# A change to a kernel

A Trainium2 kernel in raw Bass. Each change is traced through the code before it is run; then its result is given, and at the end why.

## The inputs

From the reference program:

~~~python
D_MODEL = 1024
BATCH = 1
SEQ = 256
DEPTH = 1
HEAD_DIM = 64
SB_HEADS = 8
SB_WIDTH = SB_HEADS * HEAD_DIM
RG_BLOCKS = 4
RG_BLOCK_DIM = 64
RG_WIDTH = RG_BLOCKS * RG_BLOCK_DIM
CA_HEADS = 4
CA_WIDTH = CA_HEADS * HEAD_DIM
D_MIX = SB_WIDTH + RG_WIDTH + CA_WIDTH
D_IN = 3 * SB_WIDTH + 2 * RG_WIDTH + CA_WIDTH
IN_SPLITS = (SB_WIDTH, 2 * SB_WIDTH, 3 * SB_WIDTH, 3 * SB_WIDTH + RG_WIDTH, 3 * SB_WIDTH + 2 * RG_WIDTH)
MEM_LEN = 256
CONV_WIDTH = 4
LRU_C = 8.0
SB_BLOCK = 128
N_EXPERTS = 64
TOP_K = 8
N_GROUPS = 8
TOPK_GROUPS = 4
D_EXPERT = 256
D_SHARED = 256
ROUTED_SCALE = 2.5
RMS_EPS = 1e-6
kernel_name = 'hybrid_stickbreak_rglru_memxattn_moe'
_drawn_inputs = setup_inputs
def setup_inputs(seed: int = 0) -> dict:
    key = jax.random.key(seed)
    ks = jax.random.split(key, 28)
    f = jnp.float32
    L = DEPTH
    def nrm(k, shape, fan_in):
        return jax.random.normal(k, shape, f) * fan_in ** -0.5
    def gain(k, shape):
        return 1.0 + 0.02 * jax.random.normal(k, shape, f)
    def small(k, shape):
        return 0.02 * jax.random.normal(k, shape, f)
    u = jax.random.uniform(ks[11], (L, RG_WIDTH), f, 0.9, 0.999)
    a0 = u ** (1.0 / LRU_C)
    lru_lambda = jnp.log(a0) - jnp.log1p(-a0)
    return {
        'x': jax.random.normal(ks[0], (BATCH, SEQ, D_MODEL), f),
        'mem': jax.random.normal(ks[1], (BATCH, MEM_LEN, D_MODEL), f),
        'norm_mix_g': gain(ks[2], (L, D_MODEL)),
        'norm_mem_g': gain(ks[3], (L, D_MODEL)),
        'w_in': nrm(ks[4], (L, D_MODEL, D_IN), D_MODEL),
        'conv_w': nrm(ks[5], (L, CONV_WIDTH, RG_WIDTH), CONV_WIDTH),
        'conv_b': small(ks[6], (L, RG_WIDTH)),
        'w_rgate': nrm(ks[7], (L, RG_BLOCKS, RG_BLOCK_DIM, RG_BLOCK_DIM), RG_BLOCK_DIM),
        'b_rgate': small(ks[8], (L, RG_WIDTH)),
        'w_igate': nrm(ks[9], (L, RG_BLOCKS, RG_BLOCK_DIM, RG_BLOCK_DIM), RG_BLOCK_DIM),
        'b_igate': small(ks[10], (L, RG_WIDTH)),
        'lru_lambda': lru_lambda,
        'w_mem_kv': nrm(ks[12], (L, D_MODEL, 2 * CA_WIDTH), D_MODEL),
        'q_norm_g': gain(ks[13], (L, HEAD_DIM)),
        'k_norm_g': gain(ks[14], (L, HEAD_DIM)),
        'g_out_sb': gain(ks[15], (L, SB_WIDTH)),
        'g_out_rg': gain(ks[16], (L, RG_WIDTH)),
        'g_out_ca': gain(ks[17], (L, CA_WIDTH)),
        'w_out': nrm(ks[18], (L, D_MIX, D_MODEL), D_MIX),
        'norm_ffn_g': gain(ks[19], (L, D_MODEL)),
        'w_router': nrm(ks[20], (L, D_MODEL, N_EXPERTS), D_MODEL),
        'router_bias': 0.01 * jax.random.normal(ks[21], (L, N_EXPERTS), f),
        'w_gate_e': nrm(ks[22], (L, N_EXPERTS, D_MODEL, D_EXPERT), D_MODEL),
        'w_up_e': nrm(ks[23], (L, N_EXPERTS, D_MODEL, D_EXPERT), D_MODEL),
        'w_down_e': nrm(ks[24], (L, N_EXPERTS, D_EXPERT, D_MODEL), D_EXPERT),
        'w_gate_sh': nrm(ks[25], (L, D_MODEL, D_SHARED), D_MODEL),
        'w_up_sh': nrm(ks[26], (L, D_MODEL, D_SHARED), D_MODEL),
        'w_down_sh': nrm(ks[27], (L, D_SHARED, D_MODEL), D_SHARED),
    }
def setup_inputs(seed=0):
    import zlib
    import numpy as np
    out = dict(_drawn_inputs(seed))
    spreads = {}
    factors = {'b_rgate': 3.591, 'b_igate': 2.779}
    for name, (base, spread) in spreads.items():
        noise = np.random.default_rng([zlib.crc32(name.encode()), seed]).standard_normal(out[name].shape)
        drawn = base * np.exp(spread * noise) if base else spread * noise
        out[name] = __import__('jax').numpy.asarray(drawn.astype(out[name].dtype))
    for name, factor in factors.items():
        out[name] = (out[name] * factor).astype(out[name].dtype)
    return out
~~~

## The kernel

This version passes the check below. Parts that the changes do not touch are left out, as marked.

~~~python
import concourse.bass as bass
from concourse import mybir
from contextlib import ExitStack
def hybrid_decoder_layer(
    nc: bass.Bass,
    x, mem, norm_mix_g, norm_mem_g, w_in, conv_w, conv_b, w_rgate, b_rgate, w_igate, b_igate, lru_lambda,
    w_mem_kv, q_norm_g, k_norm_g, g_out_sb, g_out_rg, g_out_ca, w_out, norm_ffn_g, w_router, router_bias,
    w_gate_e, w_up_e, w_down_e, w_gate_sh, w_up_sh, w_down_sh, out,
):
    F32, F32R, BF16, I32 = mybir.dt.float32, mybir.dt.float32r, mybir.dt.bfloat16, mybir.dt.int32
    ALU = mybir.AluOpType
    ACT = mybir.ActivationFunctionType
    AX = mybir.AxisListType
    P = 128
    _, SEQ, D = x.shape
    NT = SEQ // P
    KD = D // P
# ... lines 18 to 20 left out
    NE, GROUPS, DE = w_router.shape[2], 8, w_gate_e.shape[3]
    EG = NE // GROUPS
    KH = DE // P
# ... lines 24 to 28 left out
    RING = 4
    KB = 1024
# ... lines 31 to 33 left out
    o_R = o_A + 32 * KB
    o_V = o_R + 24 * KB
    o_O = o_V + 16 * KB
    def at(name, offset, shape, dt=F32):
        return nc.alloc_sbuf_tensor_at(name, shape, dt, offset=offset)
# ... lines 39 to 48 left out
    ring_gu = [at(f"ring_gu{s}", o_ring + 24 * KB * s, [P, 2, KD, DE]) for s in range(RING)]
    ring_d = [at(f"ring_d{s}", o_ring + 24 * KB * s + 16 * KB, [P, KH, D]) for s in range(RING)]
    xn = at("xn", o_ring, [P, NT, D])
    memn = at("memn", o_ring + 8 * KB, [P, NT, D])
    x_in = at("x_in", o_ring + 24 * KB, [P, NT, D])
# ... lines 54 to 65 left out
    mem_in = at("mem_in", o_ring + 88 * KB, [P, NT, D])
    wA = [at(f"wA{g}", o_A + 8 * KB * g, [P, KD, 256]) for g in range(4)]
    wo = at("wo", o_A, [P, KD, D])
    xg = [at(f"xg{b}", o_A + 16 * KB * b, [P, KD, 512]) for b in range(2)]
    s_sg = at("s_sg", o_A + 24 * KB, [P, NT, DE])
    s_h = at("s_h", o_A + 26 * KB, [P, NT, KH, P])
    s_hT = at("s_hT", o_A + 28 * KB, [P, KH, SEQ])
    wR = [at(f"wR{g}", o_R + 8 * KB * g, [P, KD, 256]) for g in range(3)]
    r = Space(o_R)
    rg_r = r("rg_r", [P, 2, SEQ])
    rg_i = r("rg_i", [P, 2, SEQ])
    rg_a = r("rg_a", [P, 2, SEQ])
# ... lines 78 to 83 stand in the diff
    yhi = at("yhi", o_R + 16 * KB, [P, D], F32R)
    ylo = at("ylo", o_R + 20 * KB, [P, D], F32R)
    wV = at("wV", o_V, [P, KD, SB])
    wV_lo = at("wV_lo", o_V, [P, KD, SB], F32R)
    r = Space(o_ring)
    NZ = 3 * P
    beta = [r(f"beta{b}", [P, NZ]) for b in range(2)]
    keep = [r(f"keep{b}", [P, NZ]) for b in range(2)]
    rest = [r(f"rest{b}", [P, NZ + 2]) for b in range(2)]
    wT = [r(f"wT{b}", [P, NZ]) for b in range(2)]
    ca_p = [at(f"ca_p{b}", o_V + 2 * KB * b, [P, NT, SEQ]) for b in range(2)]
    ca_pT = [at(f"ca_pT{b}", o_V + 4 * KB + 2 * KB * b, [P, 2, SEQ]) for b in range(2)]
# ... lines 96 to 107 left out
    x1 = at("x1", o_O, [P, NT, D])
    ov_xg = at("ov_xg", o_O + 8 * KB, [P, KD, P])
    g_ffn = at("g_ffn", o_O + 12 * KB + 2080 + 2 * KB, [P, D])
# ... lines 111 to 124 left out
    e_h = rt("e_h", [P, KH, P])
    e_sg = rt("e_sg", [P, DE])
    e_hT = rt("e_hT", [P, KH, P])
# ... lines 128 to 130 left out
    ov_h = rt("ov_h", [P, KH, P])
    ident = r("ident", [P, P])
# ... lines 133 to 144 left out
    stat = r("stat", [P, 16])
    gslot = r("gslot", [P, 2])
    ov_gslot = r("ov_gslot", [P, 1])
    lam = r("lam", [P, 8, 2])
    mx = r("mx", [P, 2, 4])
    ca_rs = r("ca_rs", [P, 2, NT, CA_HEADS])
    g_rs = r("g_rs", [P, 3, NT])
    grp = r("grp", [P, NT, 16])
    cnt_row = r("cnt_row", [1, 4, NE + 1])
    cum = r("cum", [1, NE + 1], I32)
    assert r.offset <= nc.sbuf_usable_end, r.offset - nc.sbuf_usable_end
    MIX, MEM, GOUT, CW, CB, BR, BI, LAM, QN, KN = 0, 8, 16, 24, 32, 34, 36, 38, 40, 41
    with ExitStack() as ctx:
        ps = ctx.enter_context(nc.psum_tensor("ps", [P, 8, 512], F32))
        U, T, Y, ACC = 0, 1, (2, 3), (4, 5, 6, 7)
        (
            x_loaded, mem_loaded, vec_loaded, wg_loaded, wV_loaded, kv_loaded, wo_loaded, x1_loaded,
            gffn_loaded, rt_loaded, rb_loaded, consts, zeroed, ssq_act, std_act, xn_dve, vec_ps, vec_dve,
            xT_ps, xT_act, xT_dve, memT_ps, memT_act, memT_dve, unit_ps, unit_act, unit_dve, conv_dve, z_ps,
            bc_act, mask_pool, w_dve, wT_ps, wT_act, o_ps, yT_dve, lam_act, lam_dve, gelu_dve, gelu_act,
            rg_act, camax_dve, cap_dve, oca_ps, oca_dve, yrg_dve, ysq_act, wo_ps, x1_dve, x2T_ps, x2T_act,
            x2T_dve, split_act, split_dve, rt_ps, score_act, route_dve, count_ps, cum_dve, s_gu_ps,
            s_sg_act, s_h_dve, s_hT_ps, s_hT_dve, s_down_ps, pick_dve, gather_ps, xg_act, xg_dve, gu_ps,
            sg_act, h_dve, hT_ps, hTs_dve, pt_ps, S_act, gslot_dve, y_ps, yhi_act, ylo_dve, scatter_ps,
            ov_pick_dve, ov_gather_ps, ov_xg_act, ov_xg_dve, ov_pt_ps, ov_S_act, ov_gslot_dve, ov_gu_ps,
            ov_sg_act, ov_h_dve, ov_hT_ps, ov_hTs_dve, ov_y_ps, ov_yhi_act, ov_ylo_dve, ov_scatter_ps,
            last_ps, out_dve, stored, act_chain, dve_chain, pool_chain, rg_dve, ca_ss_dve, ca_rt_act,
            ca_rs_dve, gates_dve, ahi_act, alo_dve, whi_act, wlo_dve, yg_act, ysum_pool, g_rt_act,
        ) = [ctx.enter_context(nc.semaphore(name)) for name in """
            x_loaded mem_loaded vec_loaded wg_loaded wV_loaded kv_loaded wo_loaded x1_loaded gffn_loaded
            rt_loaded rb_loaded consts zeroed ssq_act std_act xn_dve vec_ps vec_dve xT_ps xT_act xT_dve
            memT_ps memT_act memT_dve unit_ps unit_act unit_dve conv_dve z_ps bc_act mask_pool w_dve
            wT_ps wT_act o_ps yT_dve lam_act lam_dve gelu_dve gelu_act rg_act camax_dve cap_dve oca_ps
            oca_dve yrg_dve ysq_act wo_ps x1_dve x2T_ps x2T_act x2T_dve split_act split_dve rt_ps
            score_act route_dve count_ps cum_dve s_gu_ps s_sg_act s_h_dve s_hT_ps s_hT_dve s_down_ps
            pick_dve gather_ps xg_act xg_dve gu_ps sg_act h_dve hT_ps hTs_dve pt_ps S_act gslot_dve y_ps
            yhi_act ylo_dve scatter_ps ov_pick_dve ov_gather_ps ov_xg_act ov_xg_dve ov_pt_ps ov_S_act
            ov_gslot_dve ov_gu_ps ov_sg_act ov_h_dve ov_hT_ps ov_hTs_dve ov_y_ps ov_yhi_act ov_ylo_dve
            ov_scatter_ps last_ps out_dve stored act_chain dve_chain pool_chain rg_dve ca_ss_dve
            ca_rt_act ca_rs_dve gates_dve ahi_act alo_dve whi_act wlo_dve yg_act ysum_pool g_rt_act
        """.split()]
        wA_loaded = [ctx.enter_context(nc.semaphore(f"wA_loaded{g}")) for g in range(4)]
        wR_loaded = [ctx.enter_context(nc.semaphore(f"wR_loaded{g}")) for g in range(3)]
        gu_loaded = [ctx.enter_context(nc.semaphore(f"gu_loaded{i}")) for i in range(RING)]
        d_loaded = [ctx.enter_context(nc.semaphore(f"d_loaded{i}")) for i in range(RING)]
        block = ctx.enter_context(nc.Block())
        owner = ["act" if n % 2 == 0 else "dve" for n in range(18)]
        owner += ["dve", "dve", "act", "act"] + ["act"] * 4 + ["dve"] * 5 + [None, None] + ["dve"] * 2
        walk = [("unit", n) for n in range(4)] + [("mem_norm", 0)] + [
            ("unit", 4), ("split_w", 0), ("unit", 5), ("split_w", 1), ("unit", 6), ("unit", 7), ("memT", 0)]
        for i in range(1, 15):
            walk.append(("unit", 7 + i))
            if i <= 8:
                walk.append(("z", i - 1))
            if 3 <= i <= 10:
# ... lines 200 to 210 left out
            count = owner[:n + 1].count(owner[n])
            eng.wait_ge(unit_act if owner[n] == "act" else unit_dve, count)
        def slot(j):
            return (j + 1) % RING
        def fills(it, j):
            return 4 * it + (j + 1) // RING + 1
        def load_expert(sp, n_slot, gate_src, up_src, down_src):
            sp.dma_start(ring_gu[n_slot][:, 0], gate_src.rearrange("(p k) n -> p k n", k=KD)).then_inc(gu_loaded[n_slot], 16)
            sp.dma_start(ring_gu[n_slot][:, 1], up_src.rearrange("(p k) n -> p k n", k=KD)).then_inc(gu_loaded[n_slot], 16)
            sp.dma_start(ring_d[n_slot][:], down_src.rearrange("(p k) n -> p k n", k=KH)).then_inc(d_loaded[n_slot], 16)
        @block.sync
# ... lines 222 to 228 stand in the diff
            for v, n in ((norm_mix_g[0], 8), (norm_mem_g[0], 8), (g_out_sb[0], 4), (g_out_rg[0], 2), (g_out_ca[0], 2),
                         (conv_w[0].rearrange("t c -> (t c)"), 8), (conv_b[0], 2), (b_rgate[0], 2), (b_igate[0], 2),
                         (lru_lambda[0], 2)):
                sp.dma_start(vecs[at_row:at_row + n, :], rows(v, n)).then_inc(vec_loaded, 16)
                at_row += n
            for i, v in enumerate((q_norm_g[0], k_norm_g[0])):
                for half in range(2):
                    sp.dma_start(vecs[QN + i:QN + i + 1, half * HD:(half + 1) * HD], rows(v, 1)).then_inc(vec_loaded, 16)
            for g in range(4):
                sp.dma_start(wA[g][:], cols(256 * g, 256)).then_inc(wA_loaded[g], 16)
            sp.dma_start(mem_in[:], mem[0].rearrange("(t p) d -> p t d", p=P)).then_inc(mem_loaded, 16)
            sp.dma_start(wV[:], cols(2 * SB, SB)).then_inc(wV_loaded, 16)
            for g in (2, 0, 1):
                if g == 0:
                    sp.dma_start(w_kv[:], w_mem_kv[0].rearrange("(k p) n -> p k n", p=P)).then_inc(kv_loaded, 16)
                sp.dma_start(wR[g][:], cols(3 * SB + 256 * g, 256)).then_inc(wR_loaded[g], 16)
            sp.wait_ge(unit_ps, 10)
            load_expert(sp, 1, w_gate_e[0, 0], w_up_e[0, 0], w_down_e[0, 0])
            sp.wait_ge(unit_ps, 14)
            sp.dma_start(wo[:], w_out[0].rearrange("(k p) n -> p k n", p=P)).then_inc(wo_loaded, 16)
            sp.wait_ge(o_ps, SB_HEADS)
            load_expert(sp, 0, w_gate_sh[0], w_up_sh[0], w_down_sh[0])
            sp.wait_ge(unit_ps, 20)
            for e in (1, 2):
                load_expert(sp, slot(e), w_gate_e[0, e], w_up_e[0, e], w_down_e[0, e])
            sp.wait_ge(s_down_ps, 1)
            load_expert(sp, slot(3), w_gate_e[0, 3], w_up_e[0, 3], w_down_e[0, 3])
            sp.wait_ge(cum_dve, 1)
            with sp.Fori(0, (NE - 4) // 4) as i:
                for half in range(2):
                    p = 2 * i + half
                    done = nc.sync.value_load(cum[0:1, bass.ds(2 * p + 2, 1)], min_val=0, max_val=NE)
                    sp.wait_ge(ov_gu_ps, 2 * done + 1)
                    sp.wait_ge(gu_ps, 2 * p + 2)
                    for side in range(2):
                        e = 4 * i + 2 * half + side + 4
                        n = slot(2 * half + side)
                        sp.dma_start(ring_gu[n][:, 0], w_gate_e[0, bass.ds(e, 1)].rearrange("o (p k) n -> p (o k) n", k=KD)).then_inc(gu_loaded[n], 16)
                        sp.dma_start(ring_gu[n][:, 1], w_up_e[0, bass.ds(e, 1)].rearrange("o (p k) n -> p (o k) n", k=KD)).then_inc(gu_loaded[n], 16)
                    sp.wait_ge(y_ps, 2 * p + 2)
                    for side in range(2):
                        e = 4 * i + 2 * half + side + 4
                        n = slot(2 * half + side)
                        sp.dma_start(ring_d[n][:], w_down_e[0, bass.ds(e, 1)].rearrange("o (p k) n -> p (o k) n", k=KH)).then_inc(d_loaded[n], 16)
            for t in range(NT):
                for half in range(2):
                    sp.wait_ge(out_dve, 2 * t + half + 1)
                    c = slice(half * 512, (half + 1) * 512)
                    sp.dma_start(out[0, t * P:(t + 1) * P, c], x1[:, t, c]).then_inc(stored, 16)
            sp.wait_ge(stored, 16 * 2 * NT)
        @block.gpsimd
        def _(pool):
# ... lines 281 to 288 left out
            pool.memset(stat[:, 14:15], 0.0).then_inc(consts, 1)
            link(pool.memset(ident[:], 0.0))
            diagonal(ident[:], 1.0, ALU.not_equal, 0, P).then_inc(consts, 1)
# ... lines 292 to 307 left out
            pool.memset(stat[:, 15:16], 0.0).then_inc(zeroed, 1)
# ... lines 309 to 319 left out
            pool.dma_start(x1[:], x[0].rearrange("(t p) d -> p t d", p=P)).then_inc(x1_loaded, 16)
# ... lines 321 to 327 left out
            pool.dma_start(g_ffn[:], norm_ffn_g[0].partition_broadcast(P)).then_inc(gffn_loaded, 16)
# ... lines 329 to 332 left out
            link(pool.memset(yhi[:].bitcast(F32), 0.0))
            link(pool.memset(ylo[:].bitcast(F32), 0.0))
            pool.memset(S[1][:].bitcast(F32), 0.0).then_inc(zeroed, 1)
        @block.scalar
        def _(act):
            chain = [0]
            def link(ins):
                chain[0] += 1
                ins.then_inc(act_chain, 1)
                act.wait_ge(act_chain, chain[0])
            def squares(src, col, n0):
# ... lines 344 to 349 stand in the diff
                act.wait_ge(xn_dve, n)
                nc.scalar.activation(stat[:, col + 2:col + 4], stat[:, col + 2:col + 4], ACT.Sqrt).then_inc(std_act, 1)
# ... lines 352 to 358 stand in the diff
                wv = w[0].rearrange("(j two) c d -> two c j d", two=2)
                for half in range(2):
                    act.dma_start(t[half * HD:(half + 1) * HD], wv[half]).then_inc(wg_loaded, 16)
            act.wait_ge(vec_dve, 1)
            for k in ACT_K:
                act.wait_ge(xT_ps, k // 2 + 1)
                nc.scalar.mul(hT[:, k, :], ps[:, 4 + k // 2, k % 2 * SEQ:(k % 2 + 1) * SEQ], vec[:, MIX + k:MIX + k + 1]).then_inc(xT_act, 1)
            act.wait_ge(lam_dve, 1)
            nc.scalar.activation(lam[:, 1, :], lam[:, 0, :], ACT.Exp).then_inc(lam_act, 1)
            def evac(n):
                act.wait_ge(unit_ps, n + 1)
# ... lines 370 to 388 left out
            def evac_x2T(t):
                act.wait_ge(x2T_ps, 2 * t + 1)
                nc.scalar.copy(xn2T[:, 0:4, t * P:(t + 1) * P],
                               ps[:, 2 * t, :].rearrange("p (k q) -> p k q", k=4)).then_inc(x2T_act, 1)
# ... lines 393 to 401 left out
            def split_w(i):
                act.wait_ge((wV_loaded, kv_loaded)[i // 2], 16)
# ... lines 404 to 406 left out
            def square_and_gain(k):
                nc.scalar.activation(y_sq[:, k, :], yT[:, k, :], ACT.Square).then_inc(ysq_act, 1)
                nc.scalar.mul(yT[:, k, :], yT[:, k, :], vec[:, GOUT + k:GOUT + k + 1]).then_inc(yg_act, 1)
            for kind, n in walk:
# ... lines 411 to 416 left out
                elif kind == "mem_norm":
                    act.wait_ge(mem_loaded, 16)
# ... lines 419 to 453 left out
            for h in range(CA_HEADS):
# ... lines 455 to 457 left out
                for t in range(NT):
                    ins = nc.scalar.activation(ca_p[h % 2][:, t, :], ps[:, (22 + h) % 4, t * SEQ:(t + 1) * SEQ], ACT.Exp,
                                               bias=mx[:, t, h:h + 1], scale=SCALE,
                                               accum_out=stat[:, 8 + 2 * (h % 2) + t:9 + 2 * (h % 2) + t])
                    if t == 0:
                        link(ins)
                    else:
                        ins.then_inc(unit_act, 1)
            act.wait_ge(rg_dve, 1)
            nc.scalar.activation(rg_t[:], rg_t[:], ACT.Sqrt, scale=-1.0).then_inc(rg_act, 1)
            for g in range(3):
                if g:
                    for i in range(2):
                        act.wait_ge(yrg_dve if g == 1 else oca_dve, i + 1)
                        square_and_gain(2 + 2 * g + i)
                freed(act, SUMS[g])
                nc.scalar.activation(g_rs[:, g, :], g_rs[:, g, :], ACT.Sqrt).then_inc(g_rt_act, 1)
# ... lines 475 to 482 stand in the diff
            for t in range(NT):
# ... lines 484 to 490 stand in the diff
                act.wait_ge(gather_ps, 2 * i + 1)
                nc.scalar.copy(xg[0][:, 2 * i, :], ps[:, Y[0], :]).then_inc(xg_act, 1)
            def overflow(p):
                lo = nc.scalar.value_load(cum[0:1, bass.ds(2 * p, 1)], min_val=0, max_val=NE)
                hi = nc.scalar.value_load(cum[0:1, bass.ds(2 * p + 2, 1)], min_val=0, max_val=NE)
                with nc.scalar.If(hi > lo):
                    with nc.scalar.Fori(lo, hi) as j:
                        act.wait_ge(ov_gather_ps, 2 * j + 1)
                        nc.scalar.copy(ov_xg[:, 0:4, :], ps[:, Y[0], :].rearrange("p (a b) -> p a b", a=4)).then_inc(ov_xg_act, 1)
                        act.wait_ge(ov_pt_ps, j + 1)
                        nc.scalar.copy(ov_S[:], ps[:, T, 0:SEQ]).then_inc(ov_S_act, 1)
                        act.wait_ge(ov_gu_ps, 2 * j + 3)
                        act.wait_ge(h_dve, p + 1)
                        nc.scalar.activation(e_sg[:], ps[:, U, 0:DE], ACT.Silu).then_inc(ov_sg_act, 1)
# ... lines 505 to 509 left out
            def octets(it, gather_last):
                for j in range(8):
                    p, o, q, ob = 8 * it + j, 2 * it + j // 4, j % 4, j // 4
                    act.wait_ge(gu_ps, 2 * p + 2)
                    nc.scalar.activation(e_sg[:], ps[:, U, 0:DE], ACT.Silu).then_inc(sg_act, 1)
# ... lines 515 to 532 left out
        def _(dve):
# ... lines 534 to 538 left out
            def mean_eps(col, n_ssq):
                dve.wait_ge(ssq_act, n_ssq)
                nc.vector.tensor_scalar(stat[:, col + 2:col + 4], stat[:, col:col + 2], 1.0 / D, EPS, ALU.mult,
                                        ALU.add).then_inc(xn_dve, 1)
            def scale_rows(src, dst, col, n_std):
                dve.wait_ge(std_act, n_std)
                link(nc.vector.reciprocal(stat[:, col + 2:col + 4], stat[:, col + 2:col + 4]))
                for t in range(NT):
                    nc.vector.tensor_scalar(dst[:, t, :], src[:, t, :], stat[:, col + 2 + t:col + 3 + t], None,
                                            ALU.mult).then_inc(xn_dve, 1)
            mean_eps(0, 2)
            scale_rows(x_in, xn, 0, 1)
# ... lines 551 to 686 left out
            def ca_norm(h):
                b = h % 2
                freed(dve, 22 + h)
                sums = stat[:, 8 + 2 * b:10 + 2 * b]
                link(nc.vector.reciprocal(sums, sums))
                for t in range(NT):
                    nc.vector.tensor_scalar(ca_p[b][:, t, :], ca_p[b][:, t, :], stat[:, 8 + 2 * b + t:9 + 2 * b + t],
# ... lines 694 to 708 left out
            def residual(u):
                g, t, half = projections[u]
                if t == 0 and half == 0:
                    dve.wait_ge(g_rt_act, g + 1)
                    link(nc.vector.reciprocal(g_rs[:, g, :], g_rs[:, g, :]))
                dve.wait_ge(wo_ps, u + 1)
                if g:
                    dve.wait_ge(x1_dve, projections.index((g - 1, t, half)) + 1)
                c = slice(half * 512, (half + 1) * 512)
                nc.vector.scalar_tensor_tensor(x1[:, t, c], ps[:, ACC[2 * t + half], :], g_rs[:, g, t:t + 1], x1[:, t, c],
                                               ALU.mult, ALU.add).then_inc(x1_dve, 1)
# ... lines 720 to 739 left out
                nc.vector.tensor_tensor(yT[:, 4 + c, :], rg_g[:, c, :], rg_r[:, c, :], ALU.mult).then_inc(yrg_dve, 1)
            ca_evac(2)
            ca_evac(3)
            ca_result(0)
            dve.wait_ge(x1_loaded, 16)
            for u in range(3):
                residual(u)
            ca_result(1)
            residual(3)
            mean_square(1, RG)
            residual(4)
# ... lines 751 to 760 stand in the diff
                nc.vector.scalar_tensor_tensor(xn2[:, t], x1[:, t, :].rearrange("q (p k) -> q k p", k=KD), rms,
                                               g_ffn[:].rearrange("q (p k) -> q k p", k=KD), ALU.mult,
                                               ALU.mult).then_inc(xn_dve, 1)
            def evac_x2T(t):
                dve.wait_ge(x2T_ps, 2 * t + 2)
                nc.vector.tensor_copy(xn2T[:, 4:8, t * P:(t + 1) * P],
                                      ps[:, 2 * t + 1, :].rearrange("p (k q) -> p k q", k=4)).then_inc(x2T_dve, 1)
            def route(t):
                dve.wait_ge(score_act, t + 1)
                link(nc.vector.tensor_tensor(choice[:, t, :], score[:, t, :], rbias[:], ALU.add))
                for g in range(GROUPS):
                    nc.vector.max(top8[:, t, g, :], choice[:, t, g * EG:(g + 1) * EG]).then_inc(dve_chain, 1)
                chain[0] += GROUPS
                dve.wait_ge(dve_chain, chain[0])
                link(nc.vector.tensor_tensor(grp[:, t, 0:GROUPS], top8[:, t, :, 0], top8[:, t, :, 1], ALU.add))
                link(nc.vector.memset(grp[:, t, 12:16], -HUGE))
                link(nc.vector.max(gtop[:, t, :], grp[:, t, :]))
                link(nc.vector.match_replace(grep[:, t, :], gtop[:, t, :], grp[:, t, :], -HUGE))
                link(nc.vector.tensor_tensor(grep[:, t, 0:GROUPS], grep[:, t, 0:GROUPS], grp[:, t, 0:GROUPS], ALU.is_equal))
                link(nc.vector.tensor_scalar(grp[:, t, 0:GROUPS], grep[:, t, 0:GROUPS], -1.0, 1.0, ALU.mult, ALU.add))
                link(nc.vector.tensor_scalar(grep[:, t, 0:GROUPS], grep[:, t, 0:GROUPS], -HUGE, None, ALU.mult))
                cg = cand[:, t, :].rearrange("p (g e) -> p g e", g=GROUPS)
                taken = grp[:, t, 0:GROUPS].unsqueeze(2).to_broadcast([P, GROUPS, EG])
                off = grep[:, t, 0:GROUPS].unsqueeze(2).to_broadcast([P, GROUPS, EG])
                link(nc.vector.tensor_tensor(cg, choice[:, t, :].rearrange("p (g e) -> p g e", g=GROUPS), taken, ALU.mult))
                link(nc.vector.tensor_tensor(cg, cg, off, ALU.add))
                link(nc.vector.max(gtop[:, t, :], cand[:, t, :]))
                link(nc.vector.match_replace(repl[:, t, :], gtop[:, t, :], cand[:, t, :], HUGE))
                link(nc.vector.tensor_scalar(repl[:, t, :], repl[:, t, :], HUGE, None, ALU.is_equal))
                nc.vector.tensor_copy(picked[:, t, :], repl[:, t, :]).then_inc(route_dve, 1)
# ... lines 791 to 815 stand in the diff
                        pick[buf][:, t, :].rearrange("p (e s) -> p e s", s=SLOTS),
                        iota1[:, 0:SLOTS].unsqueeze(1).to_broadcast([P, 8, SLOTS]),
# ... lines 818 to 823 stand in the diff
            link(nc.vector.tensor_tensor(cr[:, 1, 0:NE], cr[:, 1, 0:NE], cr[:, 2, 0:NE], ALU.add))
            link(nc.vector.tensor_tensor_scan(cr[:, 0, 1:NE + 1], cr[:, 1, 0:NE], cr[:, 3, 0:NE], 0.0, ALU.add, ALU.add))
            nc.vector.tensor_copy(cum[:], cr[:, 0, :]).then_inc(cum_dve, 1)
            for t in range(NT):
                dve.wait_ge(split_act, t + 1)
                nc.vector.tensor_tensor(xlo[:, t], xn2[:, t], xhi[:, t].bitcast(F32), ALU.subtract).then_inc(split_dve, 1)
            link(nc.vector.tensor_tensor(gatew[:], repl[:], score[:], ALU.mult))
            link(nc.vector.reduce_sum(stat[:, 4:6], gatew[:], AX.X))
            link(nc.vector.tensor_scalar(stat[:, 4:6], stat[:, 4:6], 1e-20, None, ALU.add))
            link(nc.vector.reciprocal(stat[:, 4:6], stat[:, 4:6]))
            for t in range(NT):
                link(nc.vector.tensor_scalar(gatew[:, t, :], gatew[:, t, :], stat[:, 4 + t:5 + t], 2.5, ALU.mult, ALU.mult))
# ... lines 836 to 847 left out
            def hidden(dst, sem):
                nc.vector.tensor_tensor(dst[:].rearrange("q k p -> q p k"), e_sg[:].rearrange("q (p k) -> q p k", k=KH),
                                        ps[:, U, DE:2 * DE].rearrange("q (p k) -> q p k", k=KH), ALU.mult).then_inc(sem, 1)
            def hidden_T(sem):
                nc.vector.tensor_copy(e_hT[:], ps[:, U, 0:2 * P].rearrange("p (k t) -> p k t", k=KH)).then_inc(sem, 1)
# ... lines 853 to 912 left out
            for t in range(NT):
                for half in range(2):
                    dve.wait_ge(last_ps, 2 * t + half + 1)
                    c = slice(half * 512, (half + 1) * 512)
                    nc.vector.tensor_tensor(x1[:, t, c], x1[:, t, c], ps[:, ACC[2 * t + half], :], ALU.add).then_inc(out_dve, 1)
        @block.tensor
        def _(pe):
            mm = nc.tensor.matmul
            pe.wait_ge(consts, 2)
            pe.wait_ge(vec_loaded, 16 * 14)
            nc.tensor.transpose(ps[:, 3, 0:42], vecs[:], ident[0:42, 0:42]).then_inc(vec_ps, 1)
            def transposes(src, b0, sem):
                for k in range(KD):
                    for t in range(NT):
                        c = (k % 2) * SEQ + t * P
                        last = nc.tensor.transpose(ps[:, b0 + k // 2, c:c + P], src(t, k), ident[:])
# ... lines 929 to 932 left out
            def unit(n):
# ... lines 934 to 936 left out
                if n < 8 or 14 <= n < 18:
# ... lines 938 to 944 left out
                    for k in range(KD):
# ... lines 946 to 950 left out
                        last = mm(b[:, 0:SEQ], w[:, k, c:c + P], hT[:, k, :], start=k == 0, stop=k == KD - 1)
                elif n < 14:
                    if n in (10, 11):
                        pe.wait_ge(wR_loaded[2], 16)
                        c = (n - 10) * P
                        for k in range(KD):
                            last = mm(b[:, 0:CA], hT[:, k, c:c + P], wR[2][:, k, :], start=k == 0, stop=k == KD - 1)
                    else:
# ... lines 959 to 961 left out
                        for k in range(KD):
                            if k % 4 == 0:
                                pe.wait_ge(wlo_dve, 2 * i + k // 4 + 1)
                            for m, (a, w) in enumerate(((a_hi, w_hi), (a_lo, w_hi), (a_hi, w_lo))):
                                last = mm(b, a[:, k, c:c + P], w[:, k, :], start=k == 0 and m == 0,
                                          stop=k == KD - 1 and m == 2)
                elif n < 20:
                    pe.wait_ge(ca_rs_dve, 1)
                    for m in range(2):
                        for t in range(NT):
                            c = m * SEQ + t * P
                            last = nc.tensor.transpose(b[:, c:c + P], ca_raw[:, n - 18, t, m * P:(m + 1) * P], ident[:])
                elif n < 22:
                    pe.wait_ge(conv_dve, 2)
                    pe.wait_ge(wg_loaded, 64)
                    w = wg_r if n == 20 else wg_i
                    for c in range(2):
                        for half in range(2):
                            rws = slice(half * HD, (half + 1) * HD)
                            last = mm(b[rws, c * SEQ:(c + 1) * SEQ], w[rws, c, :], xc[rws, c, :], start=True, stop=True)
                elif n < 26:
# ... lines 983 to 986 left out
                    for t in range(NT):
                        last = mm(b[:, t * SEQ:(t + 1) * SEQ], qkca[rws, h // 2, t * P:(t + 1) * P],
                                  qkca[rws, 2 + h // 2, :], start=True, stop=True)
                elif n in SUMS:
                    g = SUMS.index(n)
                    pe.wait_ge(ysum_pool, g + 1)
                    for t in range(NT):
                        last = mm(b[:, t:t + 1], y_sq[:, (0, 4, 6)[g], t * P:(t + 1) * P], ones[:, 0:1], start=True, stop=True)
                elif n < 31:
                    h = n - 27
                    pe.wait_ge(cap_dve, 2 * h + 2)
                    for m in range(2):
                        for t in range(NT):
                            c = m * SEQ + t * P
                            last = nc.tensor.transpose(b[:, c:c + P], ca_p[h % 2][:, t, m * P:(m + 1) * P], ident[:])
                last.then_inc(unit_ps, 1)
            for kind, n in walk:
# ... lines 1004 to 1008 left out
                elif kind == "z":
# ... lines 1010 to 1018 left out
                    mm(ps[:, 4 + n % 2, 0:P], q[:, 0:P], k[:, 0:P], start=True, stop=True)
                    mm(ps[:, 4 + n % 2, P:NZ], q[:, P:SEQ], k, start=True, stop=True).then_inc(z_ps, 1)
                elif kind == "t":
# ... lines 1022 to 1024 left out
                    for c in range(3):
                        last = nc.tensor.transpose(ps[:, 6, c * P:(c + 1) * P], beta[n % 2][:, c * P:(c + 1) * P], ident[:])
                    last.then_inc(wT_ps, 1)
                elif kind == "av":
# ... lines 1029 to 1036 left out
                    mm(o, v_sb[:, 0, n * HD:(n + 1) * HD], wT[n % 2][:, 0:SEQ], start=True, stop=False)
                    mm(o[:, P:SEQ], v_sb[:, 1, n * HD:(n + 1) * HD], wT[n % 2][:, SEQ:NZ], start=False,
                       stop=True).then_inc(o_ps, 1)
            def ca_out(h):
# ... lines 1041 to 1046 left out
                for m in range(2):
                    last = mm(o, v_ca[:, m, h * HD:(h + 1) * HD], ca_pT[h % 2][:, m, :], start=m == 0, stop=m == 1)
                last.then_inc(unit_ps if h % 2 else oca_ps, 1)
            def project(u):
                g, t, half = projections[u]
                if u == 0:
                    pe.wait_ge(wo_loaded, 16)
                if g:
                    pe.wait_ge(x1_dve, projections.index((g - 1, t, half)) + 1)
                chunks = ((0, 1, 2, 3), (4, 5), (6, 7))[g]
                for k in chunks:
                    if t == 0 and half == 0:
                        pe.wait_ge(yg_act, k + 1)
                    last = mm(ps[:, ACC[2 * t + half], :], yT[:, k, t * P:(t + 1) * P],
# ... lines 1061 to 1084 left out
            def transpose_xn2(t):
                pe.wait_ge(xn_dve, 8 + 2 * t)
                for k in range(KD):
                    last = nc.tensor.transpose(ps[:, 2 * t + k // 4, k % 4 * P:(k % 4 + 1) * P], xn2[:, t, k, :], ident[:])
                    if k % 4 == 3:
                        last.then_inc(x2T_ps, 1)
            def router(t):
                pe.wait_ge(x2T_act, t + 1)
                pe.wait_ge(x2T_dve, t + 1)
                for k in range(KD):
                    last = mm(ps[:, 4 + t, 0:NE], xn2T[:, k, t * P:(t + 1) * P], w_rt[:, k, :],
                              start=k == 0, stop=k == KD - 1)
# ... lines 1097 to 1121 stand in the diff
            mm(pb[:, NE:2 * NE], upper[:], picked[:, 1, :], start=True, stop=False)
# ... lines 1123 to 1139 stand in the diff
                last.then_inc(gather_ps, 1)
            pe.wait_ge(split_dve, 2)
            pe.wait_ge(pick_dve, 2)
            pe.wait_ge(cum_dve, 1)
            for k in range(KD):
                if k >= 2:
                    pe.wait_ge(xg_act if k % 2 == 0 else xg_dve, k // 2)
                gather_chunk(k, 0, Y[k % 2])
            def gate_up(rows_a, rows_b, na, nb, sem, gathered=None):
                for k in range(KD):
                    if gathered is not None:
                        pe.wait_ge(xg_act if k % 2 == 0 else xg_dve, gathered + (k // 2 + 1))
                    for side, (lhs, n) in enumerate(((rows_a, na), (rows_b, nb))):
                        last = mm(ps[side * SLOTS:(side + 1) * SLOTS, U, :], lhs(k), ring_gu[n][:, :, k, :],
                                  start=k == 0, stop=k == KD - 1)
                last.then_inc(sem, 2)
            def hidden_T(h, sem):
                for kk in range(KH):
                    last = nc.tensor.transpose(ps[:, U, kk * P:(kk + 1) * P], h[:, kk, :], ident[:])
                last.then_inc(sem, 1)
            def slots_T(picks, gate_cols, sem):
                for t in range(NT):
                    nc.tensor.transpose(ps[:, T, t * P:(t + 1) * P], picks(t).bitcast(F32), ident[:])
                for t in range(NT):
                    last = mm(ps[:, T, SEQ:SEQ + 4], picks(t), gate_cols(t), start=t == 0, stop=t == NT - 1)
                last.then_inc(sem, 1)
            def down(na, nb, sem):
                for half in range(2):
                    for kk in range(KH):
                        for side, n in enumerate((na, nb)):
                            last = mm(ps[side * SLOTS:(side + 1) * SLOTS, Y[half], :],
                                      e_hT[:, kk, side * SLOTS:(side + 1) * SLOTS],
                                      ring_d[n][:, kk, half * 512:(half + 1) * 512], start=kk == 0, stop=kk == KH - 1)
                    last.then_inc(sem, 1)
            def scatter(to_token, hi, lo, sem, final=False):
                for t in range(NT):
                    for half in range(2):
                        for i, y in enumerate((hi, lo)):
                            last = mm(ps[:, ACC[2 * t + half], :], to_token[:, t * P:(t + 1) * P],
                                      y[:, half * 512:(half + 1) * 512], start=False, stop=final and i == 1,
                                      skip_group_check=True)
# ... lines 1181 to 1184 left out
            def overflow_item(p, j, n, d_fill):
                pe.wait_ge(ov_pick_dve, 2 * j + 2)
                pe.wait_ge(gates_dve, 1)
                for k in range(KD):
                    for t in range(NT):
                        last = mm(ps[:, Y[k // 4], k % 4 * P:(k % 4 + 1) * P], xn2[:, t, k, :],
# ... lines 1191 to 1207 left out
            def octets(it, gather_last):
                for j in range(8):
# ... lines 1210 to 1222 left out
                    pe.wait_ge(gu_loaded[na], 32 * fills(it, 2 * j))
                    pe.wait_ge(gu_loaded[nb], 32 * fills(it, 2 * j + 1))
# ... lines 1225 to 1283 left out
~~~

## The check

Each version is built for the chip and then run in the instruction-level simulator with its race detector on. The run must end, and the outputs must be finite and agree with the reference within bounds. A version can fail by a data race, a semaphore race, a deadlock, NaN or inf, wrong values, a read of memory that it has not written, or a refusal by the build. The simulator fills memory that was never written with NaN and refuses most reads of bytes that still belong to an earlier tile. The race detector takes semaphore waits and drains, with what follows from them, as order. Queue order serves between TensorE's matmuls and transposes, except in the row-tile case below; on another engine it does not order a compute instruction's write after an earlier compute instruction's read, whatever the distance. It also counts as data races, when nothing orders them, two engines on one PSUM bank and 32-partition quadrant, reads included; two matmuls from different row tiles of one tiling mode into one bank and quadrant; and two Pool instructions in which different Q7 cores both read or both write the same 16 partitions, the cores being counted from each operand's start partition. A wait on an engine's compute instruction covers its earlier compute instructions. Most reads of SBUF or PSUM bytes last written under another tensor's name are refused, padding included.

## Change 1, to the kernel above

~~~diff
--- before.py
+++ after.py
@@ -78,6 +78,7 @@
     rg_t = r("rg_t", [P, 2, SEQ])
     rg_u = r("rg_u", [P, 2, SEQ])
     y_sq = at("y_sq", o_R + 16 * KB, [P, KD, SEQ])
+    x1_sq = at("x1_sq", o_R + 8 * KB, [P, D])
     xhi = at("xhi", o_R, [P, NT, KD, P], F32R)
     xlo = at("xlo", o_R + 8 * KB, [P, NT, KD, P], F32R)
     xn2T = at("xn2T", o_R + 16 * KB, [P, KD, SEQ])
@@ -222,7 +223,8 @@
         def _(sp):
             def cols(c, n):
                 return w_in[0][:, c:c + n].rearrange("(k p) n -> p k n", p=P)
-            sp.dma_start(x_in[:], x[0].rearrange("(t p) d -> p t d", p=P)).then_inc(x_loaded, 16)
+            for t in range(NT):
+                sp.dma_start(x_in[:, t, :], x[0, t * P:(t + 1) * P, :]).then_inc(x_loaded, 16)
             def rows(v, n):
                 return v.rearrange("(a p) -> a p", a=n)
             at_row = 0
@@ -344,6 +346,8 @@
                 for t in range(NT):
                     if n0 + t:
                         act.wait_ge(ssq_act, n0 + t)
+                    if n0 == 0:
+                        act.wait_ge(x_loaded, 16 * (t + 1))
                     nc.scalar.activation(ca_sq[:].rearrange("p a t c -> p (a t c)"), src[:, t, :], ACT.Square,
                                          accum_out=stat[:, col + t:col + t + 1]).then_inc(ssq_act, 1)
             def root(col, n):
@@ -352,7 +356,6 @@
             act.wait_ge(consts, 1)
             nc.scalar.activation(stat[:, 14:15], stat[:, 14:15], ACT.Sqrt).then_inc(act_chain, 1)
             chain[0] += 1
-            act.wait_ge(x_loaded, 16)
             squares(x_in, 0, 0)
             root(0, 1)
             for w, t in ((w_rgate, wg_r), (w_igate, wg_i)):
@@ -475,8 +478,8 @@
             for t in range(NT):
                 act.wait_ge(x1_dve, 8 + 4 * t)
                 act.wait_ge(ssq_act, 4 + t)
-                nc.scalar.activation(ps[:, 4 + 2 * t:6 + 2 * t, :], x1[:, t, :].rearrange("p (a b) -> p a b", a=2),
-                                     ACT.Square, accum_out=stat[:, t:t + 1]).then_inc(ssq_act, 1)
+                nc.scalar.activation(x1_sq[:], x1[:, t, :], ACT.Square,
+                                     accum_out=stat[:, t:t + 1]).then_inc(ssq_act, 1)
                 act.wait_ge(xn_dve, 7 + 2 * t)
                 nc.scalar.activation(stat[:, 2 + t:3 + t], stat[:, 2 + t:3 + t], ACT.Sqrt).then_inc(std_act, 1)
                 evac_x2T(t)
@@ -484,7 +487,7 @@
                 act.wait_ge(rt_ps, t + 1)
                 nc.scalar.activation(score[:, t, :], ps[:, 4 + t, 0:NE], ACT.Sigmoid).then_inc(score_act, 1)
                 act.wait_ge(s_gu_ps, t + 1)
-                nc.scalar.activation(s_sg[:, t, :], ps[:, t, 0:DE], ACT.Silu).then_inc(s_sg_act, 1)
+                nc.scalar.activation(s_sg[:, t, :], ps[:, 6 + t, 0:DE], ACT.Silu).then_inc(s_sg_act, 1)
             for t in range(NT):
                 nc.scalar.copy(xhi[:, t], xn2[:, t]).then_inc(split_act, 1)
             for i in range(KD // 2):
@@ -751,10 +754,12 @@
             mean_square(2, CA)
             for u in range(5, 8):
                 residual(u)
-            def second_norm(t):
+            def second_norm(t, meanwhile=()):
                 dve.wait_ge(ssq_act, 5 + t)
                 rms = stat[:, 2 + t:3 + t]
                 nc.vector.tensor_scalar(rms, stat[:, t:t + 1], 1.0 / D, EPS, ALU.mult, ALU.add).then_inc(xn_dve, 1)
+                for u in meanwhile:
+                    residual(u)
                 dve.wait_ge(std_act, 3 + t)
                 link(nc.vector.reciprocal(rms, rms))
                 dve.wait_ge(gffn_loaded, 16)
@@ -791,25 +796,28 @@
             def shared_hidden(t):
                 dve.wait_ge(s_sg_act, t + 1)
                 nc.vector.tensor_tensor(s_h[:, t].rearrange("q k p -> q p k"), s_sg[:, t, :].rearrange("q (p k) -> q p k", k=KH),
-                                        ps[:, t, DE:2 * DE].rearrange("q (p k) -> q p k", k=KH), ALU.mult).then_inc(s_h_dve, 1)
-            second_norm(0)
-            residual(8)
+                                        ps[:, 6 + t, DE:2 * DE].rearrange("q (p k) -> q p k", k=KH), ALU.mult).then_inc(s_h_dve, 1)
+            second_norm(0, meanwhile=(8,))
             residual(9)
-            evac_x2T(0)
             residual(10)
             residual(11)
+            evac_x2T(0)
             second_norm(1)
             dve.wait_ge(rb_loaded, 16)
             dve.wait_ge(consts, 3)
             evac_x2T(1)
-            for t in range(NT):
-                route(t)
-                shared_hidden(t)
+            def shared_evac(t):
+                dve.wait_ge(s_hT_ps, t + 1)
+                nc.vector.tensor_copy(s_hT[:, :, t * P:(t + 1) * P],
+                                      ps[:, t, 0:KH * P].rearrange("p (k q) -> p k q", k=KH)).then_inc(s_hT_dve, 1)
+            route(0)
+            shared_hidden(0)
+            route(1)
+            shared_evac(0)
+            shared_hidden(1)
             dve.wait_ge(count_ps, 1)
             link(nc.vector.scalar_tensor_tensor(posm[:], ps[:, 3, 0:NT * NE].rearrange("p (t e) -> p t e", t=NT), 1.0,
                                                 repl[:], ALU.add, ALU.mult))
-            dve.wait_ge(s_hT_ps, 1)
-            nc.vector.tensor_copy(s_hT[:], ps[:, 2, :].rearrange("p (k t) -> p k t", k=KH)).then_inc(s_hT_dve, 1)
             def build_pick(o, buf):
                 for t in range(NT):
                     nc.vector.tensor_tensor(
@@ -818,6 +826,7 @@
                         posm[:, t, bass.ds(8 * o, 8)].unsqueeze(2).to_broadcast([P, 8, SLOTS]),
                         ALU.is_equal).then_inc(pick_dve, 1)
             build_pick(0, 0)
+            shared_evac(1)
             cr = cnt_row
             link(nc.vector.tensor_scalar(cr[:, 1, 0:NE], ps[0:1, 3, 2 * NE:3 * NE], float(SLOTS), None, ALU.is_gt))
             link(nc.vector.tensor_scalar(cr[:, 2, 0:NE], ps[0:1, 3, 2 * NE:3 * NE], float(SLOTS + P), None, ALU.is_gt))
@@ -1097,25 +1106,34 @@
                 last.then_inc(rt_ps, 1)
             def shared_gate_up(t, chunks=range(KD)):
                 for k in chunks:
-                    last = mm(ps[:, t, :], xn2T[:, k, t * P:(t + 1) * P], ring_gu[0][:, :, k, :],
+                    last = mm(ps[:, 6 + t, :], xn2T[:, k, t * P:(t + 1) * P], ring_gu[0][:, :, k, :],
                               start=k == 0, stop=k == KD - 1)
                 if k == KD - 1:
                     last.then_inc(s_gu_ps, 1)
             def shared_transpose(t):
                 pe.wait_ge(s_h_dve, t + 1)
                 for kk in range(KH):
-                    c = kk * SEQ + t * P
-                    last = nc.tensor.transpose(ps[:, 2, c:c + P], s_h[:, t, kk, :], ident[:])
+                    last = nc.tensor.transpose(ps[:, t, kk * P:(kk + 1) * P], s_h[:, t, kk, :], ident[:])
+                last.then_inc(s_hT_ps, 1)
+            def shared_down(t):
+                pe.wait_ge(s_hT_dve, t + 1)
+                for half in range(2):
+                    for kk in range(KH):
+                        last = mm(ps[:, ACC[2 * t + half], :], s_hT[:, kk, t * P:(t + 1) * P],
+                                  ring_d[0][:, kk, half * 512:(half + 1) * 512], start=kk == 0, stop=False,
+                                  skip_group_check=True)
                 return last
             transpose_xn2(0)
+            pe.wait_ge(gu_loaded[0], 32)
+            pe.wait_ge(x1_dve, 12)
             router(0)
-            pe.wait_ge(gu_loaded[0], 32)
             shared_gate_up(0, range(5))
             transpose_xn2(1)
             shared_gate_up(0, range(5, KD))
             router(1)
-            shared_gate_up(1)
+            shared_gate_up(1, range(5))
             shared_transpose(0)
+            shared_gate_up(1, range(5, KD))
             pe.wait_ge(route_dve, 2)
             pb = ps[:, 3, :]
             mm(pb[:, 0:NE], upper[:], picked[:, 0, :], start=True, stop=True)
@@ -1123,17 +1141,11 @@
             mm(pb[:, NE:2 * NE], ones_b[:], picked[:, 0, :], start=False, stop=True)
             mm(pb[:, 2 * NE:3 * NE], ones_b[:], picked[:, 0, :], start=True, stop=False)
             mm(pb[:, 2 * NE:3 * NE], ones_b[:], picked[:, 1, :], start=False, stop=True).then_inc(count_ps, 1)
-            shared_transpose(1).then_inc(s_hT_ps, 1)
             pe.wait_ge(d_loaded[0], 16)
-            pe.wait_ge(s_hT_dve, 1)
             pe.wait_ge(score_act, 2)
-            for t in range(NT):
-                for half in range(2):
-                    for kk in range(KH):
-                        last = mm(ps[:, ACC[2 * t + half], :], s_hT[:, kk, t * P:(t + 1) * P],
-                                  ring_d[0][:, kk, half * 512:(half + 1) * 512], start=kk == 0, stop=False,
-                                  skip_group_check=True)
-            last.then_inc(s_down_ps, 1)
+            shared_down(0)
+            shared_transpose(1)
+            shared_down(1).then_inc(s_down_ps, 1)
             def gather_chunk(k, buf, bank):
                 for i, (part, t) in enumerate(((xhi, 0), (xhi, 1), (xlo, 0), (xlo, 1))):
                     last = mm(ps[:, bank, :], part[:, t, k, :], pick[buf][:, t, :], start=i == 0, stop=i == 3)
~~~

### Trace

1. Hunks in order.
 - A new name `x1_sq` at o_R + 8 KB, [P, D], 4 KB.
 - One `x_in` load becomes two, both adding 16 to `x_loaded`.
 - `squares` waits `x_loaded` at 16*(t+1) when n0 == 0, and the earlier single wait goes.
 - The second norm's Square writes `x1_sq` instead of PSUM banks 4+2t and 5+2t.
 - `s_sg` and `shared_hidden` read bank 6+t instead of t.
 - `second_norm` takes `meanwhile`; residual(8) and `evac_x2T(0)` move.
 - `shared_evac(t)` reads bank t and replaces the joint copy from bank 2.
 - PE: gate/up goes to 6+t, transposes to bank t, `shared_down(t)` is split out, and `pe.wait_ge(x1_dve, 12)` is added.

2. The two loads. `sp.dma_start(x_in[:, t, :], x[0, t * P:(t + 1) * P, :]).then_inc(x_loaded, 16)` runs for t = 0 and t = 1 with nothing between them, so SP issues both back to back. Shapes are [128, 1024] on both sides. The halves of `x_in` are disjoint, so the writes themselves do not overlap.

3. The waits. With n0 = 0 the loop runs t = 0: `n0 + t` is 0, so there is no `ssq_act` wait; then `act.wait_ge(x_loaded, 16)`; then Square reads `x_in[:, 0, :]`. At t = 1 it waits `ssq_act` 1, then `x_loaded` 32. Is 16 proof that load 0 has landed?
 Each load spans 128 partitions, so k = 16 engines each post +1 as their share lands. The Trainium skill (DMA: Bandwidth & Descriptors) says the engines finish independently and that with two DMAs in flight on one semaphore, a wait for the first's 16 can pass early because the second's completions fill the count. For example, 12 from load 0 and 4 from load 1 make 16, with four engines of load 0 outstanding.
 The same page says completion is not FIFO per issuing engine, so the SP queue does not close the question. Nothing makes SP wait between t = 0 and t = 1. Hence the wait for 16 can be met by increments of either DMA: a semaphore race, and behind it an unordered read of `x_in[:, 0, :]`.

4. Do other multi-load semaphores contradict this? `vec_loaded` is waited at 16*14: ten vectors plus four half-rows, the full total. `wg_loaded` is waited at 64, four DMAs. `gu_loaded` is waited at 32*fills, both DMAs of a fill. `wA_loaded` and `wR_loaded` have one semaphore per load. The final `stored` wait is 16*2*NT = 64, the total. None of these stops at a partial count with a further DMA in flight. At 32, `x_loaded` is sound; only 16 is not.

5. `x1_sq`. rg_r, rg_i, rg_a, rg_t and rg_u take 2 KB each, so x1_sq at 8 to 12 KB covers rg_u and part of wR[1] and later xlo. Nothing reads x1_sq. xlo is written by DVE after `split_act`, which follows both squares on ACT, so the wait covers them. Is t = 1's overwrite ordered after t = 0's write? `act.wait_ge(ssq_act, 5)` needs the first square's increment, so yes. Uses of rg_u are in omitted lines; `x1_dve` 8 covers DVE's earlier instructions, and no fault shows. The operand is SBUF fp32 for ACT, which is legal, and y_sq starts at 16 KB, clear of it.

6. Banks 6 and 7. Residual(8..11) read ACC banks. PE waits `x1_dve` 12 before `router(0)`, hence before gate/up writes banks 6 and 7. Does this wait cycle? DVE reaches residual(11) after `second_norm(0)`, which needs ssq 5 and std 3. ACT supplies these after `x1_dve` 8, which residual(7) meets. `evac_x2T(0)` follows residual(11), and the router waits for it afterward. The project loop is partly omitted; no printed wait there depends on the router. The count closes.

7. The shared expert's handshake. PE: gate/up(0), transposes(1), router(1), five of the eight chunks of gate/up(1), then `s_h_dve` 1. DVE: evac(1), route(0), hidden(0). ACT: evac(1), score(0), s_sg(0) after `s_gu_ps` 1. All these predecessors precede the PE wait.
 DVE then runs route(1) on `score_act` 2, evac(0) on `s_hT_ps` 1 and hidden(1) on `s_sg_act` 2. PE finishes gate/up(1) without another DVE wait, so no cycle forms. PE counts after `route_dve` 2, `shared_down(0)` after `s_hT_dve` 1, transposes(1) after `s_h_dve` 2. DVE's build_pick waits only on `count_ps`, then evac(1) meets `s_hT_ps` 2. Closed.

8. Bank reuse. Bank 0 was last read by ACT's evac(0) and bank 1 by DVE's evac(0); the router waits both semaphores before the new transposes. `shared_down(0)` writes banks 4 and 5 after `score_act` 2. `shared_down(1)` writes 6 and 7 after `s_h_dve` 2, and DVE's hidden(1) itself waited `s_sg_act` 2, so both readers are covered. Bank 3's counts follow `x2T_dve` 2 through router(1). U and T reuse follows `s_hT_dve` 2.

9. Each `shared_down` group opens its own bank with start at kk == 0 and has no other group open there, so accumulation stays intact. Its last matmul raises `s_down_ps` after every read of ring slot 0.

10. Weighing. The PSUM moves and the split shared expert close on their waits. The early `x_loaded` wait does not: at the very start of the kernel, two DMAs in flight share one count and ACT waits for a part of it. No later order can repair that on any schedule, since both loads are always issued without a wait between. The stale read of `x_in` is its consequence, so the forecast is a semaphore race. The remaining doubt is whether the checker treats a single queue's DMAs as ordered.

Verdict before the run: it fails with a semaphore race (chance of passing: 10 in 100).

### Result

The version failed with a semaphore race.

~~~text
SemaphoreRace: Activation (I-458) waits for semaphore $100 x_loaded >= 16, which can be met by SP (I-171) (incremented it to 16) and also by SP (I-172) (incremented it to 32): on hardware the wait may pass after either.
~~~

## Trying a fix

Step 3 already found this fault. I-171 and I-172 are its two `x_in` loads on SP, which take $100 `x_loaded` to 16 and 32, and I-458 is ACT's wait for 16. Each load needs its own semaphore; a wait on SP between them would undo the overlap. Step 4's other printed totals need no mending.

~~~diff
--- before.py
+++ after.py
@@ -185,4 +185,5 @@
             ca_rt_act ca_rs_dve gates_dve ahi_act alo_dve whi_act wlo_dve yg_act ysum_pool g_rt_act
         """.split()]
+        x_halves = [ctx.enter_context(nc.semaphore("x_loaded0")), x_loaded]
         wA_loaded = [ctx.enter_context(nc.semaphore(f"wA_loaded{g}")) for g in range(4)]
         wR_loaded = [ctx.enter_context(nc.semaphore(f"wR_loaded{g}")) for g in range(3)]
@@ -225,5 +226,5 @@
                 return w_in[0][:, c:c + n].rearrange("(k p) n -> p k n", p=P)
             for t in range(NT):
-                sp.dma_start(x_in[:, t, :], x[0, t * P:(t + 1) * P, :]).then_inc(x_loaded, 16)
+                sp.dma_start(x_in[:, t, :], x[0, t * P:(t + 1) * P, :]).then_inc(x_halves[t], 16)
             def rows(v, n):
                 return v.rearrange("(a p) -> a p", a=n)
@@ -348,5 +349,5 @@
                         act.wait_ge(ssq_act, n0 + t)
                     if n0 == 0:
-                        act.wait_ge(x_loaded, 16 * (t + 1))
+                        act.wait_ge(x_halves[t], 16)
                     nc.scalar.activation(ca_sq[:].rearrange("p a t c -> p (a t c)"), src[:, t, :], ACT.Square,
                                          accum_out=stat[:, col + t:col + t + 1]).then_inc(ssq_act, 1)
~~~

Each semaphore now receives one load's 16 and is waited at 16, its full count, so neither load can stand in for the other. DVE's `scale_rows` reads both halves after `ssq_act` 2 and `std_act` 1, which follow both waits. The cost is one more semaphore, 131 named ones against the 256 on the core, of which some are reserved. The first message may have hidden a fault in `x1_sq` over `rg_u` or in the moved banks, but their printed waits close. Chance of passing: 87 in 100.

The patched version passed the check.

The pass confirms that a semaphore of its own for each `x_in` load removes the race. It cures the fault with no added order: both loads stay in flight together, and Square on the first half still waits for that half alone. The price is one semaphore. No other printed place needs the same mend. The PSUM moves and `x1_sq` passed only as part of the whole, and the patched version was not run on a chip.

## Why change 1 failed

The deciding rule is settled from the tools' source: with two DMAs on one semaphore, the increment that a wait did not count is safe only when ordered after the wait or after the increment it counted. The second load's was ordered after neither. Before the change one DMA filled all of `x_in`, and 16 was its whole count.

A chip could be harmed: stale rows summed into `stat` would spoil the first norm. Not run on a chip.

The trace in hindsight. Step 3 decided it, and its reading of the wait for 16 holds. Recounted: ten vectors and four half-rows make 14, `stored` totals 64, and `act.wait_ge(ssq_act, 4 + t)` at t = 1 needs the first x1 square.

The doubt in step 10, whether one queue's DMAs count as ordered, is settled: their completions do not. Step 5 rested on left-out uses of `rg_u`, step 6 on the partly left-out project loop. The patch leaves the PSUM moves, `x1_sq` and the split shared expert as the change made them, so the patched version's pass supports the conclusions of steps 5 to 9, in the simulator only.

To carry over. When one DMA is split into several on the same semaphore, check every wait below the full total: with the loads in flight together, only the total proves that a given one has landed. Give each piece that is waited for separately its own semaphore, or order the later load's issue after the wait or after the counted load's completion, which gives up the overlap.
